# A change to a kernel

A Trainium2 kernel in Tile. Each change is traced through the code before it is run; then its result is given, and at the end why.

## The inputs

From the reference program:

~~~python
D_MODEL = 1024
BATCH = 1
SEQ = 1024
DEPTH = 2
N_MIXERS = 2
N_A = (DEPTH + N_MIXERS - 1) // N_MIXERS
N_B = DEPTH // N_MIXERS
RWKV_HEAD = 64
RWKV_HEADS = D_MODEL // RWKV_HEAD
D_DECAY_LORA = max(32, int(round(1.8 * D_MODEL ** 0.5 / 32)) * 32)
D_AAA_LORA = max(32, int(round(1.8 * D_MODEL ** 0.5 / 32)) * 32)
D_MV_LORA = max(32, int(round(1.3 * D_MODEL ** 0.5 / 32)) * 32)
D_GATE_LORA = max(32, int(round(0.6 * D_MODEL ** 0.8 / 32)) * 32)
GN_EPS = RWKV_HEAD * 1e-5
ATT_HEADS = 16
ATT_HEAD_DIM = D_MODEL // ATT_HEADS
KV_LATENT = 128
IDX_HEADS = 8
IDX_DIM = 64
TOPK_MAX = 256
TOPK_DIV = 4
Q_BLOCK = 128
DSA_PROJ = ATT_HEADS * ATT_HEAD_DIM + KV_LATENT + IDX_HEADS * IDX_DIM + IDX_DIM + IDX_HEADS
REL_BUCKETS = 32
REL_MAX_DIST = 128
FFN_HIDDEN = -(-8 * D_MODEL // (3 * 256)) * 256
DEEPNORM_ALPHA = (2 * DEPTH) ** 0.25
DEEPNORM_BETA = (8 * DEPTH) ** -0.25
LN_EPS = 1e-5
kernel_name = 'hybrid_rwkv7_dsa_deepnorm_adaln'
~~~

The reference program's inputs, by name, type and shape:

~~~text
x: float32 [1, 1024, 1024]
c: float32 [1, 1024]
ada_w: float32 [2, 1024, 6144]
ada_b: float32 [2, 6144]
ln_g: float32 [2, 2, 1024]
ln_b: float32 [2, 2, 1024]
ffn_w_in: float32 [2, 1024, 5632]
ffn_w_out: float32 [2, 2816, 1024]
rwkv_mu: float32 [1, 6, 1024]
rwkv_w_rkv: float32 [1, 3, 1024, 1024]
rwkv_w0: float32 [1, 1024]
rwkv_w1: float32 [1, 1024, 64]
rwkv_w2: float32 [1, 64, 1024]
rwkv_a0: float32 [1, 1024]
rwkv_a1: float32 [1, 1024, 64]
rwkv_a2: float32 [1, 64, 1024]
rwkv_v0: float32 [0, 1024]
rwkv_v1: float32 [0, 1024, 32]
rwkv_v2: float32 [0, 32, 1024]
rwkv_g1: float32 [1, 1024, 160]
rwkv_g2: float32 [1, 160, 1024]
rwkv_k_k: float32 [1, 1024]
rwkv_k_a: float32 [1, 1024]
rwkv_r_k: float32 [1, 16, 64]
rwkv_lnx_g: float32 [1, 1024]
rwkv_lnx_b: float32 [1, 1024]
rwkv_w_out: float32 [1, 1024, 1024]
dsa_w_in: float32 [1, 1024, 1736]
dsa_kv_norm: float32 [1, 128]
dsa_w_uk: float32 [1, 16, 64, 128]
dsa_w_uv: float32 [1, 16, 128, 64]
dsa_w_out: float32 [1, 1024, 1024]
rel_bias: float32 [32, 16]
~~~

## The kernel

This version passes the check below. Parts that the changes do not touch are left out, as marked.

~~~python
import math
from contextlib import ExitStack
import numpy as np
import concourse.bass as bass
import concourse.tile as tile
from concourse import mybir
from concourse._compat import with_exitstack
F32 = mybir.dt.float32
F32R = mybir.dt.float32r
BF16 = mybir.dt.bfloat16
I32 = mybir.dt.int32
I16 = mybir.dt.int16
AF = mybir.ActivationFunctionType
OP = mybir.AluOpType
AX = mybir.AxisListType
PSUM = bass.MemoryType.PSUM
P = 128
T = 1024
D = 1024
KT = D // P
HN = 512
NTT = HN // P
FH = 2816
FT = FH // P
KAPPA = math.exp(-0.5)
ALPHA = 4.0 ** 0.25
LN_EPS = 1e-5
GN_EPS = 64e-5
# ... lines 29 to 32 left out
C_ID, C_CEN, C_SEL, C_M, C_M64, C_RST, C_CS, C_CN, C_E4 = 0, 128, 256, 512, 768, 832, 896, 1024, 1152
C_ALL = 1153
def constants():
# ... lines 36 to 39 left out
    for ft in range(KT):
# ... lines 41 to 52 left out
    oh = np.zeros((32, 384), np.float32)
    for i in range(384):
        n = 255 - i
        if 0 <= n <= 127:
            if n < 16:
                bk = n
            else:
                bk = min(31, 16 + int(np.float32(np.log(np.float32(n / 16.0))) / math.log(8.0) * 16))
            oh[bk, i] += 1.0
            oh[31, i] -= 1.0
    return a, oh
def dap(ap, off, dims):
    return bass.AP(tensor=ap.tensor, offset=ap.offset + off, ap=[list(d) for d in dims])
@with_exitstack
# ... lines 67 to 74 stand in the diff
    cur = []
    def banks(st, name, **bufs):
        cur.append((pool(st, name, space=PSUM), bufs))
        st.callback(cur.pop)
# ... lines 79 to 84 stand in the diff
    V = nc.vector
    A = nc.scalar
    G = nc.gpsimd
    dma = nc.sync.dma_start
    def act(o, i, f=AF.Identity, **kw):
        return A.activation(o, i, f, **kw)
    lastv = [None]
    def sub(eng, lo, x, hi):
        i = eng.tensor_tensor(lo, x, hi.bitcast(F32), op=OP.subtract)
        if eng is V:
            lastv[0] = i
    def hilo(hi, lo, x, eng=G):
        V.tensor_scalar(hi, x, 1.0, None, op0=OP.mult)
        sub(eng, lo, x, hi)
    def gmul(o, x, y):
        G.tensor_tensor(o, x, y, op=OP.mult)
    cst = cp.tile([P, C_ALL], F32, name="cst")
    dma(cst, a["cst"])
    ident = cst[:, C_ID:C_ID + P]
# ... lines 104 to 106 left out
    modf = cp.tile([P, 2, 48], F32, name="modf")
# ... lines 108 to 112 left out
        r2 = p0.tile([P, P], F32, name="r2")
# ... lines 114 to 127 left out
        pt = pst()
# ... lines 129 to 133 left out
        csr = cp.tile([P, 8, 32], F32, name="csr")
        V.tensor_copy(csr, pt[:, 264:272, None].to_broadcast([P, 8, 32]))
    mu = vf[:, 0:48]
    w0, a0, kkv, kav, rkv, lxg, lxb = (vf[:, 48 + 8 * i:56 + 8 * i] for i in range(7))
    lng = lambda l, s: vf[:, NV1 + (2 * l + s) * 8:NV1 + (2 * l + s) * 8 + 8]
    lnb = lambda l, s: vf[:, NV1 + 32 + (2 * l + s) * 8:NV1 + 40 + (2 * l + s) * 8]
    adb = [vf[:, NV1 + 64:NV1 + 112], vf[:, NV1 + 112:NV1 + 160]]
# ... lines 141 to 144 left out
    ones = cp.tile([P, 1], F32, name="ones")
    V.memset(ones, 1.0)
    mhalf = cp.tile([P, 8], F32, name="mhalf")
    V.memset(mhalf, -0.5)
    low = [V, V, G]
    def wst():
        return wp.tile([P, 1024], F32, tag="wst", bufs=3, name="wst")
    def split(st, n=1024, step=512):
# ... lines 153 to 160 stand in the diff
            hi.append(h_)
            lo.append(l_)
        return hi, lo
    def wcols(w, off, ld, ncol=P):
        st = wst()
        dma(st[:, :KT * ncol].rearrange("p (k n) -> p k n", n=ncol), dap(w, off, [[ld, P], [P * ld, KT], [1, ncol]]))
        kp = 512 // ncol
        hi, lo = split(st, KT * ncol, kp * ncol)
        v = lambda t: [t[k // kp][:, k % kp * ncol:k % kp * ncol + ncol] for k in range(KT)]
        return v(hi), v(lo)
    def wrows(w, k0, nk, col, ld):
        st = wst()
        dma(st[:, :nk * 512].rearrange("p (k n) -> p k n", n=512),
            dap(w, k0 * P * ld + col, [[ld, P], [P * ld, nk], [1, 512]]))
        hi, lo = split(st, nk * 512)
        return hi, lo
    def mm3(o, lh, ll, rh, rl, first, last):
        mm(o, lh, rh, start=first, stop=False)
        mm(o, lh, rl, start=False, stop=False)
        mm(o, ll, rh, start=False, stop=last)
    bank = ["g"]
    def proj_fm(w, off, ld, xhi, xlo, ncol=P, c=slice(0, 512)):
        wh, wl = wcols(w, off, ld, ncol)
        o = psx(bank[0])
        for k in range(KT):
# ... lines 186 to 194 stand in the diff
                    dap(a["ada_w"], l * D * 6 * D + 2 * k2 * P * 6 * D + j * 512, [[6 * D, P], [P * 6 * D, 2], [1, 512]]))
                for i in range(2):
                    k = 2 * k2 + i
                    q = 32 * (k % 4)
                    mm(o[q:q + 32, :], csr[:, k, :], st[:, i * 512:i * 512 + 512], start=k < 4, stop=k >= 4,
                       skip_group_check=True)
                if k2 < 3:
# ... lines 202 to 204 left out
            mp = pst()
# ... lines 206 to 209 left out
    def take(gen, n=1000):
        for _ in range(n):
            if next(gen, gen) is gen:
                return
    es = [slice(0, 64), slice(64, 128)]
    def weave(ga, na, gb, nb):
        ia = ib = 0
        while ga or gb:
            if ga and (not gb or ia * nb <= ib * na):
                ia += 1
                ga = None if next(ga, ga) is ga else ga
# ... lines 221 to 242 stand in the diff
        r = tmp()[:48, :P]
        V.tensor_copy(r, pt[:48, :P])
        dma(modd[l], r)
    hsc = cp.tile([P, 4, 8], F32, name="hsc")
    hbi = cp.tile([P, 4, 8], F32, name="hbi")
    def hin_vec(l, s):
        i = 2 * l + s
        sh = modf[:, l, 24 * s:24 * s + 8]
        sc = modf[:, l, 24 * s + 8:24 * s + 16]
        if i == 0:
            V.tensor_scalar(hsc[:, 0, :], sc, 1.0, None, op0=OP.add)
            V.tensor_copy(hbi[:, 0, :], sh)
        else:
            pl, p_s = (i - 1) // 2, (i - 1) % 2
            V.scalar_tensor_tensor(hsc[:, i, :], sc, 1.0, lng(pl, p_s), op0=OP.add, op1=OP.mult)
            V.scalar_tensor_tensor(hbi[:, i, :], sc, 1.0, lnb(pl, p_s), op0=OP.add, op1=OP.mult)
            V.tensor_tensor(hbi[:, i, :], hbi[:, i, :], sh, op=OP.add)
# ... lines 260 to 262 left out
        st = wst()
# ... lines 264 to 270 left out
    with ExitStack() as st:
        ta = pool(st, "ada0")
        take(ada(0, 0, 4, lambda: ta.tile([P, D], F32, tag="ast", bufs=12, name="ast"),
                 lambda: ta.tile([P, 512], F32, tag="pm", bufs=2, name="pm")))
    hin_vec(0, 0)
    zd = [[tc.dram_tile([HN, D], F32, name=f"z{i}_{h}") for h in range(2)] for i in range(3)]
    bkd = [tc.dram_tile([P, KT, 2, HN], F32, name=f"bkd{h}") for h in range(2)]
    vad = [tc.dram_tile([P, 3, KT, HN], F32, name=f"var{h}") for h in range(2)]
    nsd = [tc.dram_tile([KT, P, HN], F32, name=f"nsd{h}") for h in range(2)]
    tsd = [tc.dram_tile([128, 64, 64], F32, name=f"tsd{h}") for h in range(2)]
    t1d = [tc.dram_tile([128, 32, 32], F32, name=f"t1d{h}") for h in range(2)]
    sgd = [tc.dram_tile([160, HN], F32, name=f"sgd{h}") for h in range(2)]
# ... lines 283 to 290 stand in the diff
    def head_rows_out(rows, dst):
        for q in range(4):
            for r in range(2):
                dma(dst[2 * q + 8 * r:2 * q + 8 * r + 2, :], rows[32 * q + 2 * r:32 * q + 2 * r + 2, :])
    def head_bcast(t, src, ft):
        for e in range(2):
            dma(t[64 * e:64 * e + 64, :], dap(src, (2 * ft + e) * HN, [[0, 64], [1, HN]]))
    def ptile(p1, tag="tmp", bufs=7):
# ... lines 299 to 308 left out
        for ft in range(KT):
# ... lines 310 to 313 left out
        for tt in range(NTT):
# ... lines 315 to 342 left out
        for ft in range(KT):
# ... lines 344 to 354 left out
        for src, r0, n in ((pg, 0, 128), (pg2, 128, 32)):
# ... lines 356 to 364 left out
        tmp = lambda tag="tmp", bufs=7: ptile(p1, tag, bufs)
# ... lines 366 to 403 left out
        xh, xl = mix2(1)
        low_rank_out()
        kt = []
        ss = psu()
        for ft in range(KT):
# ... lines 409 to 417 left out
        xh, xl = mix2(2)
# ... lines 419 to 421 left out
        r64 = p1.tile([P, 64], F32, tag="r64", name="r64")
        flat = lambda t: t.rearrange("a (b c) -> (a b) c", c=64)
# ... lines 424 to 428 left out
        for ft in range(KT):
# ... lines 430 to 464 left out
        xh, xl = mix2(0)
        ss = psu()
        for ft in range(KT):
# ... lines 468 to 482 left out
    def tinv_dve(hf, tp):
        for b in range(2):
            n_ = tp.tile([P, 32, 32], F32, tag="tn", name="tn")
            x_ = tp.tile([P, 32, 32], F32, tag="tx", name="tx")
# ... lines 487 to 490 left out
            for s in range(31):
                m = 31 - s
                t_ = tp.tile([P, 256], F32, tag="tt", bufs=1, name="tt")
                tv = t_[:, :m * (s + 1)].rearrange("p (t j) -> p t j", j=s + 1)
                V.tensor_tensor(tv, n_[:, s + 1:32, s, None].to_broadcast([P, m, s + 1]),
                                x_[:, s, None, 0:s + 1].to_broadcast([P, m, s + 1]), op=OP.mult)
                V.tensor_tensor(x_[:, s + 1:32, 0:s + 1], x_[:, s + 1:32, 0:s + 1], tv, op=OP.add)
                yield
            if b == 0:
                dma(t1d[hf], x_)
            xt = tp.tile([P, 32, 32], F32, tag="tn", name="tn")
# ... lines 502 to 508 stand in the diff
            uq = g * 32 + q * 8
            dma(n1[qs[q]], dap(nsd[hf], (uq % 16 * 64 + 32) * HN + uq // 16 * 64, [[HN, 32], [64 * HN, 8], [1, 32]]))
            dma(t1[qs[q]], dap(t1d[hf], uq * 1024, [[32, 32], [1024, 8], [1, 32]]))
# ... lines 512 to 522 stand in the diff
    with ExitStack() as st:
        zp = pool(st, "zp")
        zz = zp.tile([P, 1024], F32, name="zz")
        V.memset(zz, 0.0)
        for hf in range(2):
            dma(dap(tsd[hf], 32 * 64, [[4096, P], [64, 32], [1, 32]]), zz.rearrange("p (a b) -> p a b", b=32))
    with ExitStack() as st:
# ... lines 530 to 543 left out
        def between1(i):
# ... lines 545 to 551 left out
            elif i < 16:
                take(ti[1], 9)
                if i % 2 == 0:
                    tinv_merge(0, (i - 10) // 2, tpA)
            else:
                take(ti[1])
                tinv_merge(0, 3, tpA)
        take(hg[0])
        rwkv_proj(0, p1, heads[0], between0)
        take(hg[1])
# ... lines 562 to 573 stand in the diff
        if 2 * l + s == 0:
            return g, None, None
        i = 2 * l + s - 1
        lg, lb = big(), big()
        dma(lg, dap(a["ln_g"], i * D, [[0, P], [1, D]]))
        dma(lb, dap(a["ln_b"], i * D, [[0, P], [1, D]]))
        V.tensor_scalar(lg, lg, ALPHA, None, op0=OP.mult)
        V.tensor_scalar(lb, lb, ALPHA, None, op0=OP.mult)
        return g, lg, lb
    def resid(l, s, hf, tt, lnt, r=None):
        held = r is not None
        if not held:
            r = rz.tile([P, D], F32, tag="R", bufs=4, name="R")
        i = 2 * l + s
        if i == 0:
            dma(r, a["x"][0, hf * HN + tt * P:hf * HN + tt * P + P, :])
            V.tensor_scalar(r, r, ALPHA, None, op0=OP.mult)
        else:
            if not held:
                dma(r, zd[i - 1][hf][tt * P:tt * P + P, :])
            G.tensor_tensor(r, r, lnt[1], op=OP.mult)
            G.tensor_tensor(r, r, lnt[2], op=OP.add)
        return r
    def evac_y(r, o, n, lnt, tp):
        t = tp()
        V.scalar_tensor_tensor(t, lnt[0][:, n * 512:n * 512 + 512], 1.0, o, op0=OP.add, op1=OP.mult)
        V.tensor_tensor(r[:, n * 512:n * 512 + 512], r[:, n * 512:n * 512 + 512], t, op=OP.add)
    def layernorm(l, s, hf, tt, r, tp):
        st6 = tp.tile([P, 2, 6], F32, tag="st6", bufs=2, name="st6")
        for n in range(2):
            V.bn_stats(st6[:, n, :], r[:, n * 512:n * 512 + 512])
        mv = tp.tile([P, 4], F32, tag="mv", bufs=2, name="mv")
        V.bn_aggr(mv[:, 0:2], st6)
        V.tensor_scalar(mv[:, 1:2], mv[:, 1:2], LN_EPS, None, op0=OP.add)
        G.tensor_tensor(mv[:, 2:3], mv[:, 1:2], mhalf[:, 0:1], op=OP.pow)
# ... lines 609 to 615 stand in the diff
        else:
            V.tensor_tensor(r, r, fin[0], op=OP.mult)
# ... lines 618 to 800 stand in the diff
            for tt in range(NTT):
                zt.append(big())
                dma(zt[tt], zd[i - 1][hf][tt * P:tt * P + P, :])
        hi, lo = [], []
        for ft in range(KT):
# ... lines 806 to 846 stand in the diff
        with ExitStack() as st:
            tp = pool(st, f"ffn{l}{hfs[0]}")
# ... lines 849 to 856 stand in the diff
                sl = tp.tile([P, HN], F32, tag="sl", bufs=2, name="sl")
                act(sl[:, c], og[:, c], AF.Silu)
                ou = proj_fm(win, bi + FH + j * P, 2 * FH, *x, c=c)
                V.tensor_tensor(sl[:, c], sl[:, c], ou[:, c], op=OP.mult)
                hilo(h_[:, c], l_[:, c], sl[:, c], V)
            for hf in hfs:
                for g, (j0, j1) in enumerate(FG):
                    hh, hl = [], []
# ... lines 865 to 871 stand in the diff
                                    hl.append(hid())
                                gate_up(j, slice(q * 256, q * 256 + 256), hh[j], hl[j])
                                step(hl[j])
                    for j in range(j0 + len(hh), j1):
                        hh.append(hid())
# ... lines 877 to 890 stand in the diff
                    if g == 2 and hf != hfs[-1]:
# ... lines 892 to 898 stand in the diff
                            step(wl[0])
                            for i_, tt in enumerate(tts):
                                for i in range(nk):
                                    k = k2 + i
                                    mm3(o[i_], hh[k][:, tt * P:tt * P + P], hl[k][:, tt * P:tt * P + P],
                                        wh[i], wl[i], k == 0, k == j1 - j0 - 1)
                        for i_, tt in enumerate(tts):
                            evac_y(rr[tt], o[i_], n, lnt, yt)
                        if tt2 is not None and n == 1:
                            if l == 1 and tt2 == 0:
                                fin.clear()
                                for nm in ("ln_g", "ln_b"):
                                    fin.append(big())
                                    dma(fin[-1], dap(a[nm], 3 * D, [[0, P], [1, D]]))
                            for tt in tts:
                                layernorm(l, 1, hf, tt, rr[tt], tp)
# ... lines 915 to 921 stand in the diff
    rcd = [tc.dram_tile([KT, 8, P], F32, name=f"rcd{h}") for h in range(2)]
    kw = ExitStack()
    with kw:
        ak = pool(kw, "attkeep")
# ... lines 926 to 1092 left out
        def attention(hf):
            with ExitStack() as st:
# ... lines 1095 to 1111 left out
                for p in range(KT):
# ... lines 1113 to 1121 left out
                    bias = tp.tile([P, 2, 256], F32, tag="bias", bufs=2, name="bias")
                    dma(bias, dap(bsd, 2 * p * P * (BW + 1) + 127, [[BW, P], [P * (BW + 1), 2], [1, 256]]))
                    sm = tp.tile([P, 16], F32, tag="sm", bufs=2, name="sm")
                    for e in range(2):
# ... lines 1126 to 1130 left out
                        lh = tp.tile([P, HN], F32R, tag="lh", bufs=2, name="lh")
# ... lines 1132 to 1162 left out
                        for s in range(nb[3]):
# ... lines 1164 to 1171 left out
                            last = V.tensor_tensor(pl[:, sl_], pt[:, sl_], ph[:, sl_].bitcast(F32), op=OP.subtract)
# ... lines 1173 to 1185 left out
                    pt = pst()
# ... lines 1187 to 1190 left out
                    rb = tp.tile([P, 4, P], F32, tag="rb", name="rb")
                    for e in range(2):
                        dma(rb[64 * e:64 * e + 64], dap(rcd[hf], p * 8 * P + e * P, [[0, 64], [2 * P, 4], [1, P]]))
                    end = p, rb, oT
                finish(*end)
            with ExitStack() as st:
                tp = pool(st, f"atto{hf}")
# ... lines 1198 to 1204 stand in the diff
            kvn = tp.tile([P, P], F32, name="kvn")
            dma(kvn, dap(a["dsa_kv_norm"], 0, [[0, P], [1, P]]))
            kih = tp.tile([P, T], F32R, name="kih")
            kil = tp.tile([P, T], F32R, name="kil")
            bank[0] = "g"
# ... lines 1210 to 1216 left out
        bank[0] = "u"
        zt, x = attention(0)
# ... lines 1219 to 1222 left out
        zt, x = attention(1)
    ffn(1, (1,), zt, x=x)
# ... lines 1225 to 1245 left out
~~~

## The check

Each version is built for the chip and then run in the instruction-level simulator with its race detector on. The run must end, and the outputs must be finite and agree with the reference within bounds. A version can fail by a data race, a semaphore race, a deadlock, NaN or inf, wrong values, a read of memory that it has not written, or a refusal by the build. The simulator fills memory that was never written with NaN and refuses most reads of bytes that still belong to an earlier tile. Tile gives a tile its slot at its first write; tiles of one tag take their slots in the order in which the code first writes them, while other ready work may be reordered; a deadlock over slots is found when the kernel is built. The race detector takes semaphore waits and drains, with what follows from them, as order. Queue order serves between TensorE's matmuls and transposes, except in the row-tile case below; on another engine it does not order a compute instruction's write after an earlier compute instruction's read, whatever the distance. It also counts as data races, when nothing orders them, two engines on one PSUM bank and 32-partition quadrant, reads included; two matmuls from different row tiles of one tiling mode into one bank and quadrant; and two Pool instructions in which different Q7 cores both read or both write the same 16 partitions, the cores being counted from each operand's start partition. A wait on an engine's compute instruction covers its earlier compute instructions. Most reads of SBUF or PSUM bytes last written under another tensor's name are refused, padding included.

## Change 1, to the kernel above

~~~diff
--- before.py
+++ after.py
@@ -67,8 +67,10 @@
 def trunk(ctx, tc, a, out):
     nc = tc.nc
     S = ctx.enter_context
-    def pool(st, name, bufs=1, space=None):
+    def pool(st, name, bufs=1, space=None, side=None):
         kw = {} if space is None else {"space": space}
+        if side:
+            kw["side"] = side
         return st.enter_context(tc.tile_pool(name=name, bufs=bufs, reuse_waits="tile", **kw))
     cp = pool(ctx, "const")
     wp = pool(ctx, "w")
@@ -79,6 +81,7 @@
     def psx(tag):
         p, bufs = cur[-1]
         return p.tile([P, 512], F32, tag=tag, bufs=bufs[tag], name="ps" + tag)
+    duo = lambda n: [psg(), psx("x") if n and "x" in cur[-1][1] else psg()]
     psg, pst, psu = (lambda: psx("g")), (lambda: psx("t")), (lambda: psx("u"))
     quad = lambda: [psg(), psg(), psg(), psx("x")]
     mm = nc.tensor.matmul
@@ -153,8 +156,8 @@
         hi, lo = [], []
         for c in range(0, n, step):
             m = min(step, n - c)
-            h_ = wp.tile([P, 512], F32R, tag="whi", bufs=6, name="whi")
-            l_ = wp.tile([P, 512], F32R, tag="wlo", bufs=6, name="wlo")
+            h_ = wp.tile([P, 512], F32R, tag="whi", bufs=5, name="whi")
+            l_ = wp.tile([P, 512], F32R, tag="wlo", bufs=5, name="wlo")
             A.copy(h_[:, :m], st[:, c:c + m])
             sub(low[0], l_[:, :m], st[:, c:c + m], h_[:, :m])
             low.append(low.pop(0))
@@ -186,9 +189,9 @@
             mm3(o[:ncol, c], wh[k], wl[k], xhi[k][:, c], xlo[k][:, c], k == 0, k == KT - 1)
         return o
     modd = [tc.dram_tile([48, P], F32, name=f"modd{l}") for l in range(2)]
-    def ada(l, j0, j1, stage, tmp):
+    def ada(l, j0, j1, stage, tmp, tag="l"):
         for j in range(j0, j1):
-            o = psx("l")
+            o = psx(tag)
             for k2 in range(4):
                 st = stage()
                 dma(st.rearrange("p (k n) -> p k n", n=512),
@@ -221,22 +224,6 @@
             else:
                 ib += 1
                 gb = None if next(gb, gb) is gb else gb
-    def ada_v(l, j, stage, tmp):
-        acc = tmp()
-        for k2 in range(4):
-            st = stage()
-            dma(st.rearrange("p (k n) -> p k n", n=512),
-                dap(a["ada_w"], l * D * 6 * D + 2 * k2 * P * 6 * D + j * 512, [[6 * D, P], [P * 6 * D, 2], [1, 512]]))
-            for i in range(2):
-                k = 2 * k2 + i
-                if k == 0:
-                    V.tensor_scalar(acc, st[:, 0:512], csr[:, 0, 0:1], None, op0=OP.mult)
-                else:
-                    V.scalar_tensor_tensor(acc, st[:, i * 512:i * 512 + 512], csr[:, k, 0:1], acc, op0=OP.mult, op1=OP.add)
-        mp = pst()
-        for i in range(4):
-            mm(mp[:, i:i + 1], acc[:, i * P:(i + 1) * P], ones, start=i == 0, stop=True, skip_group_check=True)
-        V.tensor_tensor(modf[:, l, j * 4:j * 4 + 4], mp[:, 0:4], adb[l][:, j * 4:j * 4 + 4], op=OP.add)
     def ada_done(l, tmp):
         pt = pst()
         nc.tensor.transpose(pt[:48, :P], modf[:, l, :], ident)
@@ -283,8 +270,7 @@
     rsd = [tc.dram_tile([16, HN], F32, name=f"rsd{h}") for h in range(2)]
     ssd = [tc.dram_tile([16, HN], F32, name=f"ssd{h}") for h in range(2)]
     bod = [tc.dram_tile([16, HN], F32, name=f"bod{h}") for h in range(2)]
-    vsd = [tc.dram_tile([8, 2, HN], F32, name=f"vsd{h}") for h in range(2)]
-    vrd = [tc.dram_tile([8, 2, HN], F32, name=f"vrd{h}") for h in range(2)]
+    vrd = [tc.dram_tile([16, 256], F32, name=f"vrd{q}") for q in range(4)]
     f1 = cp.tile([P, KT, 16], F32, name="f1")
     f2 = cp.tile([P, KT, 16], F32, name="f2")
     hcar = cp.tile([P, KT], F32, name="hcar")
@@ -502,7 +488,7 @@
             V.tensor_copy(xt, x_.rearrange("p t j -> p j t"))
             dma(dap(tsd[hf], b * (32 * 64 + 32), [[4096, P], [64, 32], [1, 32]]), xt)
             yield
-    def tinv_merge(hf, g, tp):
+    def tinv_merge(hf, g, tp, tag="t"):
         n1, t1, t2 = (tp.tile([P, 8, 32], F32, tag=f"m{i}", name=f"m{i}") for i in range(3))
         qs = [slice(32 * q, 32 * q + 32) for q in range(4)]
         for q in range(4):
@@ -512,11 +498,11 @@
             dma(t2[qs[q]], dap(tsd[hf], uq * 4096 + 32 * 64 + 32, [[64, 32], [4096, 8], [1, 32]]))
         for lh in (n1, t1):
             r_ = tp.tile([P, 8, 32], F32, tag="mr", bufs=2, name="mr")
-            for q in range(4):
-                o = pst()
-                for u in range(8):
-                    mm(o[qs[q], u * 32:u * 32 + 32], lh[qs[q], u, :], t2[qs[q], u, :], start=True, stop=True)
-                A.copy(r_[qs[q]].rearrange("p a b -> p (a b)"), o[qs[q], :256])
+            o = psx(tag)
+            for u in range(8):
+                for q in range(4):
+                    mm(o[qs[q], u * 32:u * 32 + 32], lh[qs[q], u, :], t2[qs[q], u, :], start=True, stop=True, skip_group_check=True)
+            A.copy(r_.rearrange("p a b -> p (a b)"), o[:, :256])
             t2 = r_
         for q in range(4):
             dma(dap(tsd[hf], (g * 32 + q * 8) * 4096 + 32, [[64, 32], [4096, 8], [1, 32]]), r_[qs[q]])
@@ -562,12 +548,11 @@
         rwkv_proj(1, p1, heads[1], between1)
     sa.close()
     low[:] = [V, V, G]
-    banks(ctx, "psB", t=2, u=2, g=3, x=1)
+    sb = ExitStack()
+    banks(sb, "psB", t=1, u=2, g=2, b=2, c=1)
+    bank[0] = "u"
     rz = pool(ctx, "rz")
     gbp = pool(ctx, "gb")
-    hp = pool(ctx, "hin")
-    def hint():
-        return hp.tile([P, HN], F32R, tag="hin", bufs=16, name="hin")
     def ln_tiles(l, s, big):
         g = gbp.tile([P, D], F32, tag="G", name="G")
         dma(g, dap(modd[l], (24 * s + 16) * P, [[0, P], [1, D]]))
@@ -609,7 +594,7 @@
         V.scalar_tensor_tensor(mv[:, 3:4], mv[:, 0:1], -1.0, mv[:, 2:3], op0=OP.mult, op1=OP.mult)
         act(r, r, scale=mv[:, 2:3], bias=mv[:, 3:4])
         i = 2 * l + s
-        if i == 2:
+        if i == 2 or (i == 0 and hf == 0):
             pass
         elif i < 3:
             dma(zd[i][hf][tt * P:tt * P + P, :], r)
@@ -618,183 +603,34 @@
             V.tensor_tensor(r, r, fin[1], op=OP.add)
             dma(out[0, hf * HN + tt * P:hf * HN + tt * P + P, :], r)
     fin = []
-    def out_proj(w, l, s, hf, xh, xl, tp, big, yt):
-        lnt = ln_tiles(l, s, big)
-        rr = [resid(l, s, hf, tt, lnt) for tt in range(NTT)]
+    def hin_pair(i, zt, hi, lo, c0, tmp):
+        for f0 in range(0, KT, 2):
+            pt = pst()
+            for f in range(2):
+                for j in range(2):
+                    nc.tensor.transpose(pt[:, (2 * f + j) * P:(2 * f + j + 1) * P], zt[j][:, (f0 + f) * P:(f0 + f + 1) * P], ident)
+            for f in range(2):
+                ft, c, o = f0 + f, slice(c0, c0 + 256), pt[:, f * 256:f * 256 + 256]
+                t = tmp()[:, 0:256]
+                act(hi[ft][:, c], o, scale=hsc[:, i, ft:ft + 1], bias=hbi[:, i, ft:ft + 1])
+                V.tensor_scalar(t, o, hsc[:, i, ft:ft + 1], hbi[:, i, ft:ft + 1], op0=OP.mult, op1=OP.add)
+                V.tensor_tensor(lo[ft][:, c], t, hi[ft][:, c].bitcast(F32), op=OP.subtract)
+    def out_pair(w, l, s, hf, q, xh, xl, c0, lnt, rr, tp):
+        c = [slice(c0 + i * P, c0 + i * P + P) for i in range(2)]
         for n in range(2):
-            o = quad()
+            o = duo(n)
             for k2 in range(KT // 2):
                 wh, wl = wrows(w, 2 * k2, 2, n * 512, D)
-                for tt in range(NTT):
-                    for i in range(2):
-                        k = 2 * k2 + i
-                        mm3(o[tt], xh[k][:, tt * P:tt * P + P], xl[k][:, tt * P:tt * P + P], wh[i], wl[i],
-                            k == 0, k == KT - 1)
-            for tt in range(NTT):
-                evac_y(rr[tt], o[tt], n, lnt, yt)
-        for tt in range(NTT):
-            layernorm(l, s, hf, tt, rr[tt], tp)
-        return rr
-    with ExitStack() as st:
-        p2 = pool(st, "core")
-        ct = [(p2.tile([P, KT, 2, 64], F32, name=f"ctbk{i}"), p2.tile([P, KT, 64], F32, name=f"ctv{i}"),
-               p2.tile([P, 4, KT, 64], F32, name=f"ctar{i}")) for i in range(2)]
-        ttp = [p2.tile([P, KT, 2, 64], F32, name=f"ttp{i}") for i in range(2)]
-        uv = [p2.tile([P, 2, KT, 64], F32, name=f"uv{i}") for i in range(2)]
+                for i in range(2):
+                    for j in range(2):
+                        k = 2 * k2 + j
+                        mm3(o[i], xh[k][:, c[i]], xl[k][:, c[i]], wh[j], wl[j], k == 0, k == KT - 1)
+                yield
+            for i in range(2):
+                evac_y(rr[i], o[i], n, lnt, lambda: tp.tile([P, 512], F32, tag="yt", bufs=2, name="yt"))
         for i in range(2):
-            V.memset(ct[i][2][64:128, 0:2], 0.0)
-            V.memset(ct[i][2][0:64, 2:4], 0.0)
-            G.memset(ttp[i], 0.0)
-            G.memset(uv[i], 0.0)
-        s_cur = p2.tile([P, KT, 64], F32, tag="S", bufs=2, name="S")
-        V.memset(s_cur, 0.0)
-        mask2 = cst[:, None, C_M:C_M + 256].to_broadcast([P, 2, 256])
-        def load_chunk(hf, c):
-            (cbk, cv, car), tt_ = ct[c % 2], ttp[c % 2]
-            t = slice(c * 64, c * 64 + 64)
-            fl = lambda v: v.rearrange("p a f t -> p (a f) t")
-            dma(fl(cbk), fl(bkd[hf][:, :, :, t]))
-            dma(cv, vad[hf][:, 0, :, t])
-            for e in range(2):
-                dma(fl(car[64 * e:64 * e + 64, 2 * e:2 * e + 2]), fl(vad[hf][64 * e:64 * e + 64, 1:3, :, t]))
-            for e in range(2):
-                dma(tt_[64 * e:64 * e + 64, :, e, :], dap(tsd[hf], (c * 16 + e) * 4096, [[64, 64], [2 * 4096, KT], [1, 64]]))
-        def pre_chunk(hf, c):
-            (cbk, cv, car), w_ = ct[c % 2], uv[c % 2]
-            load_chunk(hf, c)
-            g1 = []
-            for p in range(0, KT, 2):
-                o = psg()
-                for i in range(2):
-                    for e in range(2):
-                        u = (2 * i + e) * P
-                        mm(o[:, u:u + P], cbk[:, p + i].rearrange("p a t -> p (a t)"),
-                           car[:, 2 * e:2 * e + 2, p + i, :], start=True, stop=True)
-                g = p2.tile([P, 2, 2, P], F32, tag="g1", bufs=5, name="g1")
-                V.tensor_tensor(g.rearrange("p a e t -> p a (e t)"), o.rearrange("p (a x) -> p a x", x=256), mask2, op=OP.mult)
-                g1.append(g)
-            bk = []
-            for p in range(0, KT, 4):
-                o = pst()
-                for i in range(4):
-                    nc.tensor.transpose(o[:, i * P:i * P + P], cbk[:, p + i].rearrange("p a t -> p (a t)"), ident)
-                b = p2.tile([P, 4, 2, 64], F32, tag="bk", bufs=4, name="bk")
-                A.copy(b.rearrange("p a e j -> p (a e j)"), o)
-                bk.append(b)
-            o = pst()
-            for p in range(KT):
-                for e in range(2):
-                    r0 = 64 * (1 - e)
-                    mm(o[r0:r0 + 64, p * 64:p * 64 + 64], cv[:, p, :], cst[:, C_CEN + 64 * e:C_CEN + 64 * e + 64],
-                       start=True, stop=True)
-            for e in range(2):
-                r0 = 64 * (1 - e)
-                A.copy(w_[r0:r0 + 64, e].rearrange("p a i -> p (a i)"), o[r0:r0 + 64, :])
-            return g1, bk
-        def chain_chunk(hf, c, s_cur, g1, bk, yq, ss):
-            (cbk, cv, car), tt_, w_ = ct[c % 2], ttp[c % 2], uv[c % 2]
-            z = psu()
-            for p in range(KT):
-                for e in range(2):
-                    r0 = 64 * e
-                    zz_ = z[r0:r0 + 64, p * 64:p * 64 + 64]
-                    mm(zz_, car[:, 2 * e, p, :], s_cur[:, p, :], start=True, stop=False)
-                    mm(zz_, g1[p // 2][:, p % 2, e, 0:64], w_[:, e, p, :], start=False, stop=True)
-            zs = p2.tile([P, KT, 64], F32, tag="zs", bufs=2, name="zs")
-            V.tensor_copy(zs.rearrange("p a i -> p (a i)"), z)
-            o = psu()
-            for p in range(KT):
-                for e in range(2):
-                    mm(o[64 * e:64 * e + 64, p * 64:p * 64 + 64], tt_[:, p, e, :], zs[:, p, :], start=True, stop=True)
-            V.tensor_copy(w_[0:64, 0].rearrange("p a i -> p (a i)"), o[0:64, :])
-            A.copy(w_[64:128, 1].rearrange("p a i -> p (a i)"), o[64:128, :])
-            gc = hf * 8 + c
-            s_new = None
-            if gc < 15:
-                o = psu()
-                for p in range(KT):
-                    for e in range(2):
-                        mm(o[64 * e:64 * e + 64, p * 64:p * 64 + 64], bk[p // 4][:, p % 4, e, :], w_[:, e, p, :], start=True, stop=True)
-                s_new = p2.tile([P, KT, 64], F32, tag="S", bufs=2, name="S")
-                fac = p2.tile([P, KT], F32, tag="fac", bufs=2, name="fac")
-                G.tensor_tensor(fac, f1[:, :, gc], f2[:, :, gc + 1], op=OP.mult)
-                V.tensor_tensor(s_new.rearrange("p a i -> p (a i)"), o, s_cur.rearrange("p a i -> p (a i)"), op=OP.add)
-                V.tensor_tensor(s_new, s_new, fac[:, :, None].to_broadcast([P, KT, 64]), op=OP.mult)
-            o = psg()
-            for p in range(KT):
-                for e in range(2):
-                    yy = o[64 * e:64 * e + 64, p * 64:p * 64 + 64]
-                    mm(yy, s_cur[:, p, :], car[:, 2 * e + 1, p, :], start=True, stop=False)
-                    mm(yy, w_[:, e, p, :], g1[p // 2][:, p % 2, e, 64:128], start=False, stop=True)
-            o3 = o.rearrange("p (a t) -> p a t", t=64)
-            c4 = c % 4
-            A.copy(yq[:, :, c4 * 64:c4 * 64 + 64], o3)
-            sq = p2.tile([P, KT, 64], F32, tag="sq", bufs=2, name="sq")
-            act(sq, o3, AF.Square)
-            mm(ss[32 * c4:32 * c4 + 32, :], cst[:, C_SEL:C_SEL + 32], sq.rearrange("p a t -> p (a t)"), start=True, stop=True,
-               skip_group_check=True)
-            return s_new
-        def post_q(hf, q, yq, ss, oh, ol):
-            rs = p2.tile([P, HN], F32, tag="rs", bufs=1, name="rs")
-            A.copy(rs, ss)
-            for c4 in range(4):
-                dma(vsd[hf][4 * q + c4], rs[32 * c4:32 * c4 + 2, :])
-            r64 = p2.tile([64, 64], F32, tag="r64", name="r64")
-            flat = lambda t: t[4 * q:4 * q + 4].rearrange("c e (b t) -> (c e b) t", t=64)
-            dma(r64, flat(vsd[hf]))
-            V.tensor_scalar(r64, r64, 1.0 / 64, GN_EPS, op0=OP.mult, op1=OP.add)
-            act(r64, r64, AF.Sqrt)
-            V.reciprocal(r64, r64)
-            dma(flat(vrd[hf]), r64)
-            t0 = q * 256
-            sg = p2.tile([P, 256], F32, tag="sg", bufs=2, name="sg")
-            sg2 = p2.tile([32, 256], F32, tag="sg2", bufs=1, name="sg2")
-            dma(sg, sgd[hf][0:128, t0:t0 + 256])
-            dma(sg2, sgd[hf][128:160, t0:t0 + 256])
-            g2 = wst()
-            dma(g2, a["rwkv_g2"][0, 0:128, :])
-            g2b = wst()
-            dma(g2b[0:32, :], a["rwkv_g2"][0, 128:160, :])
-            for ft in range(KT):
-                o = psg()[:, 0:256]
-                mm(o, g2[:, ft * P:ft * P + P], sg, start=True, stop=False)
-                mm(o, g2b[0:32, ft * P:ft * P + P], sg2, start=False, stop=True)
-                rb = p2.tile([P, 4, 64], F32, tag="rb", bufs=2, name="rb")
-                bb = p2.tile([P, 256], F32, tag="bb", bufs=2, name="bb")
-                for e in range(2):
-                    dma(rb[64 * e:64 * e + 64], dap(vrd[hf], (4 * q * 2 + e) * HN + ft * 64, [[0, 64], [2 * HN, 4], [1, 64]]))
-                    dma(bb[64 * e:64 * e + 64, :], dap(bod[hf], (2 * ft + e) * HN + t0, [[0, 64], [1, 256]]))
-                vt = p2.tile([P, 256], F32, tag="vt", bufs=2, name="vt")
-                dma(vt, vad[hf][:, 0, ft, t0:t0 + 256])
-                gmul(bb, bb, vt)
-                r2 = rb.rearrange("p a b -> p (a b)")
-                V.tensor_tensor(r2, r2, yq[:, ft, :], op=OP.mult)
-                V.scalar_tensor_tensor(r2, r2, lxg[:, ft:ft + 1], bb, op0=OP.mult, op1=OP.add)
-                V.scalar_tensor_tensor(r2, r2, lxb[:, ft:ft + 1], o, op0=OP.add, op1=OP.mult)
-                A.copy(oh[ft][:, t0:t0 + 256], r2)
-                V.tensor_tensor(ol[ft][:, t0:t0 + 256], r2, oh[ft][:, t0:t0 + 256].bitcast(F32), op=OP.subtract)
-        pend = []
-        pre = pre_chunk(0, 0)
-        for hf in range(2):
-            oh = [hint() for _ in range(KT)]
-            ol = [hint() for _ in range(KT)]
-            for q in range(2):
-                yq = p2.tile([P, KT, 256], F32, tag="yq", bufs=2, name="yq")
-                ss = psu()
-                for c in range(4 * q, 4 * q + 4):
-                    s_cur = chain_chunk(hf, c, s_cur, *pre, yq, ss)
-                    gc = hf * 8 + c + 1
-                    if gc < 16:
-                        pre = pre_chunk(gc // 8, gc % 8)
-                    if 2 <= gc < 6:
-                        tinv_merge(1, gc - 2, p2)
-                post_q(hf, q, yq, ss, oh, ol)
-            out_proj(a["rwkv_w_out"], 0, 0, hf, oh, ol, p2, None,
-                     lambda: p2.tile([P, 512], F32, tag="yt", bufs=2, name="yt"))
-    bank[0] = "u"
-    bp = pool(ctx, "big")
-    def big():
-        return bp.tile([P, D], F32, tag="z4", bufs=8, name="z4")
+            layernorm(l, s, hf, 2 * q + i, rr[i], tp)
+        yield
     def hin_prep(i, hf, zt=None):
         if zt is None:
             zt = []
@@ -806,41 +642,252 @@
             pt = pst()
             for tt in range(NTT):
                 nc.tensor.transpose(pt[:, tt * P:tt * P + P], zt[tt][:, ft * P:ft * P + P], ident)
-            t = bp.tile([P, HN], F32, tag="hf32", bufs=2, name="hf32")
+            t = hf32()
             hi.append(hint())
             lo.append(hint())
             act(hi[ft], pt, scale=hsc[:, i, ft:ft + 1], bias=hbi[:, i, ft:ft + 1])
             V.tensor_scalar(t, pt, hsc[:, i, ft:ft + 1], hbi[:, i, ft:ft + 1], op0=OP.mult, op1=OP.add)
             V.tensor_tensor(lo[ft], t, hi[ft].bitcast(F32), op=OP.subtract)
         return hi, lo
-    def hin_pair(i, q, zt, hi, lo):
-        for f0 in range(0, KT, 2):
-            pt = pst()
-            for f in range(2):
-                for j in range(2):
-                    nc.tensor.transpose(pt[:, (2 * f + j) * P:(2 * f + j + 1) * P], zt[2 * q + j][:, (f0 + f) * P:(f0 + f + 1) * P], ident)
-            for f in range(2):
-                ft, c, o = f0 + f, slice(q * 256, q * 256 + 256), pt[:, f * 256:f * 256 + 256]
-                t = bp.tile([P, HN], F32, tag="hf32", bufs=2, name="hf32")[:, 0:256]
-                act(hi[ft][:, c], o, scale=hsc[:, i, ft:ft + 1], bias=hbi[:, i, ft:ft + 1])
-                V.tensor_scalar(t, o, hsc[:, i, ft:ft + 1], hbi[:, i, ft:ft + 1], op0=OP.mult, op1=OP.add)
-                V.tensor_tensor(lo[ft][:, c], t, hi[ft][:, c].bitcast(F32), op=OP.subtract)
-    def out_pair(w, l, s, hf, q, xh, xl, lnt, rr, tp):
-        c = [slice(q * 256 + i * P, q * 256 + i * P + P) for i in range(2)]
-        for n in range(2):
-            o = [psg(), psx("gx"[n])]
-            for k2 in range(KT // 2):
-                wh, wl = wrows(w, 2 * k2, 2, n * 512, D)
+    QN = 256
+    flat = lambda v: v.rearrange("p a b -> p (a b)")
+    one = dict(start=True, stop=True, skip_group_check=True)
+    cs_ = ExitStack()
+    p2 = pool(cs_, "core", side="right")
+    ttp = [p2.tile([P, KT, 64], F32, name=f"ttp{i}") for i in range(2)]
+    uv = [p2.tile([P, 2, KT, 64], F32, name=f"uv{i}") for i in range(2)]
+    for i in range(2):
+        G.memset(uv[i], 0.0)
+    state = [p2.tile([P, KT, 64], F32, tag="S", bufs=2, name="S")]
+    V.memset(state[0], 0.0)
+    fs = ExitStack()
+    fq = pool(fs, "ffnq")
+    oq = lambda: fq.tile([P, QN], F32R, tag="oq", bufs=32, name="oq")
+    yt = lambda: fq.tile([P, 512], F32, tag="yt", bufs=2, name="yt")
+    def pre_chunk(gc, res):
+        hf, c = gc // 8, gc % 8
+        t = slice(c * 64, c * 64 + 64)
+        w_ = uv[gc % 2]
+        cbk = p2.tile([P, KT, 2, 64], F32, tag="cbk", bufs=2, name="cbk")
+        cv = p2.tile([P, KT, 64], F32, tag="cv", bufs=2, name="cv")
+        car = p2.tile([P, 2, KT, 64], F32, tag="car", bufs=2, name="car")
+        fa = lambda v: v.rearrange("p f a t -> p (f a) t")
+        dma(fa(cbk), fa(bkd[hf][:, :, :, t]))
+        dma(fa(car), fa(vad[hf][:, 1:3, :, t]))
+        dma(cv, vad[hf][:, 0, :, t])
+        for e in range(2):
+            dma(ttp[gc % 2][es[e]], dap(tsd[hf], (c * 16 + e) * 4096, [[64, 64], [2 * 4096, KT], [1, 64]]))
+        g1 = [[None, None], [None, None]]
+        bk = []
+        for h in range(2):
+            for e in range(2):
+                o = psx("b")
+                for i in range(4):
+                    p = 4 * h + i
+                    mm(o[:, i * P:i * P + P], flat(cbk[es[e], p]), car[es[e], :, p, :], **one)
+                g = p2.tile([P, 4, P], F32, tag="g1", bufs=5, name="g1")
+                m = cst[:, None, C_M + e * P:C_M + e * P + P].to_broadcast([P, 4, P])
+                V.tensor_tensor(g, o.rearrange("p (a x) -> p a x", x=P), m, op=OP.mult)
+                g1[e][h] = g
+                yield
+            o = psx("b")
+            for i in range(4):
+                nc.tensor.transpose(o[:, i * P:i * P + P], flat(cbk[:, 4 * h + i]), ident)
+            b = p2.tile([P, 4, 2, 64], F32, tag="bk", bufs=3, name="bk")
+            A.copy(b.rearrange("p a e j -> p (a e j)"), o)
+            bk.append(b)
+            yield
+        o = psx("b")
+        for p in range(KT):
+            for e in range(2):
+                mm(o[es[1 - e], p * 64:p * 64 + 64], cv[:, p, :], cst[:, C_CEN + 64 * e:C_CEN + 64 * e + 64], **one)
+        for e in range(2):
+            A.copy(flat(w_[es[1 - e], e]), o[es[1 - e], :])
+        res += [car, g1, bk]
+        yield
+    def chain_chunk(gc, res, yq, st_, nxt):
+        c = gc % 4
+        car, g1, bk = res
+        tt_, w_, s_cur = ttp[gc % 2], uv[gc % 2], state[-1]
+        psc = lambda: psx("c")
+        kw = dict(skip_group_check=True)
+        both = [(p, e, slice(p * 64, p * 64 + 64)) for p in range(KT) for e in range(2)]
+        z = psc()
+        for p, e, c_ in both:
+            mm(z[es[e], c_], car[es[e], 0, p, :], s_cur[es[e], p, :], start=True, stop=False, **kw)
+            mm(z[es[e], c_], g1[e][p // 4][:, p % 4, 0:64], w_[:, e, p, :], start=False, stop=True, **kw)
+        zs = p2.tile([P, KT, 64], F32, tag="zs", name="zs")
+        V.tensor_copy(flat(zs), z)
+        yield
+        take(nxt, 1)
+        o = psc()
+        for p, e, c_ in both:
+            mm(o[es[e], c_], tt_[es[e], p, :], zs[es[e], p, :], **one)
+        V.tensor_copy(flat(w_[0:64, 0]), o[0:64, :])
+        A.copy(flat(w_[64:128, 1]), o[64:128, :])
+        yield
+        if gc < 15:
+            o = psc()
+            for p, e, c_ in both:
+                mm(o[es[e], c_], bk[p // 4][:, p % 4, e, :], w_[:, e, p, :], **one)
+            s_new = p2.tile([P, KT, 64], F32, tag="S", bufs=2, name="S")
+            fac = p2.tile([P, KT], F32, tag="fac", bufs=2, name="fac")
+            G.tensor_tensor(fac, f1[:, :, gc], f2[:, :, gc + 1], op=OP.mult)
+            V.tensor_tensor(flat(s_new), o, flat(s_cur), op=OP.add)
+            V.tensor_tensor(s_new, s_new, fac[:, :, None].to_broadcast([P, KT, 64]), op=OP.mult)
+            state.append(s_new)
+        yield
+        o = psx("b")
+        for p, e, c_ in both:
+            mm(o[es[e], c_], s_cur[es[e], p, :], car[es[e], 1, p, :], start=True, stop=False, **kw)
+            mm(o[es[e], c_], w_[:, e, p, :], g1[e][p // 4][:, p % 4, 64:128], start=False, stop=True, **kw)
+        A.copy(yq[:, :, c * 64:c * 64 + 64], o.rearrange("p (a t) -> p a t", t=64))
+        sq = p2.tile([P, KT, 64], F32, tag="sq", name="sq")
+        act(flat(sq), o, AF.Square)
+        yield
+        take(nxt, 2)
+        yield
+        take(nxt, 2)
+        yield
+        ss = psx("b")
+        for p in range(KT):
+            mm(ss[0:64, 2 * p:2 * p + 2], sq[:, p, :], cst[:, C_SEL:C_SEL + 2], **one)
+        V.tensor_scalar(st_[:, c * 16:c * 16 + 16], ss[0:64, 0:16], 1.0 / 64, GN_EPS, op0=OP.mult, op1=OP.add)
+        take(nxt)
+        yield
+    def post(Q, yq, st_, oh, ol):
+        hf, t0 = Q // 2, Q % 2 * QN
+        act(st_, st_, AF.Sqrt)
+        V.reciprocal(st_, st_)
+        pt = psx("b")
+        for c in range(4):
+            nc.tensor.transpose(pt[0:16, c * 64:c * 64 + 64], st_[:, c * 16:c * 16 + 16], ident[0:64, 0:64])
+        vr = p2.tile([P, QN], F32, tag="vt", bufs=2, name="vt")[0:16, :]
+        A.copy(vr, pt[0:16, 0:QN])
+        dma(vrd[Q], vr)
+        sg = p2.tile([P, QN], F32, tag="sg", name="sg")
+        sg2 = p2.tile([P, QN], F32, tag="sg2", name="sg2")
+        dma(sg, sgd[hf][0:128, t0:t0 + QN])
+        for q in range(4):
+            dma(sg2[32 * q:32 * q + 32, :], sgd[hf][128:160, t0:t0 + QN])
+        g2b = p2.tile([P, 256], F32, tag="g2b", name="g2b")
+        dma(g2b, dap(a["rwkv_g2"], 128 * D, [[256, 4], [D, 32], [1, 256]]))
+        yield
+        for ft in range(KT):
+            r2 = p2.tile([P, QN], F32, tag="rb", bufs=2, name="rb")
+            bb = p2.tile([P, QN], F32, tag="bb", bufs=2, name="bb")
+            for e in range(2):
+                dma(r2[es[e], :], dap(vrd[Q], (2 * ft + e) * QN, [[0, 64], [1, QN]]))
+                dma(bb[es[e], :], dap(bod[hf], (2 * ft + e) * HN + t0, [[0, 64], [1, QN]]))
+            vt = p2.tile([P, QN], F32, tag="vt", bufs=2, name="vt")
+            dma(vt, vad[hf][:, 0, ft, t0:t0 + QN])
+            o = psx("b")[:, 0:QN]
+            if ft % 2 == 0:
+                g2 = p2.tile([P, 256], F32, tag="g2", name="g2")
+                dma(g2, a["rwkv_g2"][0, 0:128, ft * P:ft * P + 256])
+            mm(o, g2[:, ft % 2 * P:ft % 2 * P + P], sg, start=True, stop=False)
+            q = slice(ft // 2 * 32, ft // 2 * 32 + 32)
+            mm(o, g2b[q, ft % 2 * P:ft % 2 * P + P], sg2[q, :], start=False, stop=True)
+            gmul(bb, bb, vt)
+            V.tensor_tensor(r2, r2, yq[:, ft, :], op=OP.mult)
+            V.scalar_tensor_tensor(r2, r2, lxg[:, ft:ft + 1], bb, op0=OP.mult, op1=OP.add)
+            V.scalar_tensor_tensor(r2, r2, lxb[:, ft:ft + 1], o, op0=OP.add, op1=OP.mult)
+            oh.append(oq())
+            ol.append(oq())
+            A.copy(oh[ft], r2)
+            sub(G, ol[ft], r2, oh[ft])
+            yield
+    def core(Q, oh, ol):
+        yq = p2.tile([P, KT, QN], F32, tag="yq", name="yq")
+        st_ = p2.tile([64, 64], F32, tag="st", name="st_")
+        for gc in range(4 * Q, 4 * Q + 4):
+            if 4 <= gc < 8:
+                tinv_merge(1, gc - 4, p2, "b")
+            r2 = []
+            for _ in chain_chunk(gc, nxt0.pop(), yq, st_, pre_chunk(gc + 1, r2) if gc < 15 else iter(())):
+                yield
+            nxt0.append(r2)
+        for _ in post(Q, yq, st_, oh, ol):
+            yield
+    FQ = ((0, 6), (6, 12), (12, 17), (17, 22))
+    def gate_up(l, j, x, c, h_, l_, tp, lo, n=512):
+        og = proj_fm(a["ffn_w_in"], l * D * 2 * FH + j * P, 2 * FH, *x, c=c)
+        sl = tp.tile([P, n], F32, tag="sl", bufs=2, name="sl")
+        act(sl[:, c], og[:, c], AF.Silu)
+        yield
+        ou = proj_fm(a["ffn_w_in"], l * D * 2 * FH + FH + j * P, 2 * FH, *x, c=c)
+        V.tensor_tensor(sl[:, c], sl[:, c], ou[:, c], op=OP.mult)
+        hilo(h_[:, c], l_[:, c], sl[:, c], lo)
+        yield
+    def ffn_quarter(Q, x, rr, lnt, groups):
+        for g in groups:
+            j0, j1 = FQ[g]
+            hh, hl = [], []
+            if g == 0:
+                hin_pair(1, rr, *x, 0, lambda: fq.tile([P, QN], F32, tag="hf", bufs=1, name="hf"))
+            for j in range(j0, j1):
+                for t in (hh, hl):
+                    t.append(fq.tile([P, QN], F32R, tag="hid", bufs=12, name="hid"))
+                for _ in gate_up(0, j, x, slice(0, QN), hh[-1], hl[-1], fq, G, QN):
+                    yield
+            if g == 0:
                 for i in range(2):
-                    for j in range(2):
-                        k = 2 * k2 + j
-                        mm3(o[i], xh[k][:, c[i]], xl[k][:, c[i]], wh[j], wl[j], k == 0, k == KT - 1)
+                    resid(0, 1, 0, 2 * Q + i, lnt, rr[i])
+            for n in range(2):
+                o = duo(n)
+                for k2 in range(0, j1 - j0, 2):
+                    nk = min(2, j1 - j0 - k2)
+                    wh, wl = wrows(a["ffn_w_out"], j0 + k2, nk, n * 512, D)
+                    for i in range(2):
+                        for j in range(nk):
+                            k = k2 + j
+                            mm3(o[i], hh[k][:, i * P:i * P + P], hl[k][:, i * P:i * P + P], wh[j], wl[j], k == 0, k == j1 - j0 - 1)
+                    yield
+                for i in range(2):
+                    evac_y(rr[i], o[i], n, lnt, yt)
+        if groups[-1] == 3:
+            for i in range(2):
+                layernorm(0, 1, 0, 2 * Q + i, rr[i], fq)
+            yield
+    lnt0 = fq.tile([P, D], F32, name="gate0"), None, None
+    dma(lnt0[0], dap(modd[0], 16 * P, [[0, P], [1, D]]))
+    lnt1 = [fq.tile([P, D], F32, name=f"lnt{i}") for i in range(3)]
+    for t, v, o in ((lnt1[0], modd[0], 40 * P), (lnt1[1], a["ln_g"], 0), (lnt1[2], a["ln_b"], 0)):
+        dma(t, dap(v, o, [[0, P], [1, D]]))
+    for t in lnt1[1:]:
+        V.tensor_scalar(t, t, ALPHA, None, op0=OP.mult)
+    x_ = [([], []) for Q in range(4)]
+    rr_ = {}
+    def rwkv_out(Q):
+        rr_[Q] = [resid(0, 0, Q // 2, 2 * (Q % 2) + i, lnt0, None if Q < 2 else big()) for i in range(2)]
+        return out_pair(a["rwkv_w_out"], 0, 0, Q // 2, Q % 2, *x_[Q], 0, lnt0, rr_[Q], fq)
+    def chain(*gens):
+        for g in gens:
+            for _ in g():
                 yield
-            for i in range(2):
-                evac_y(rr[2 * q + i], o[i], n, lnt, lambda: tp.tile([P, 512], F32, tag="yt", bufs=2, name="yt"))
-        for i in range(2):
-            layernorm(l, s, hf, 2 * q + i, rr[2 * q + i], tp)
-        yield
+    nxt0 = [[]]
+    take(pre_chunk(0, nxt0[0]))
+    weave(core(0, *x_[0]), 29, ada(1, 0, 12, wst, yt, "g"), 48)
+    ada_done(1, yt)
+    hin_vec(1, 0)
+    hin_vec(1, 1)
+    weave(chain(*[lambda Q=Q: core(Q, *x_[Q]) for Q in (1, 2, 3)]), 87,
+          chain(lambda: rwkv_out(0), lambda: ffn_quarter(0, x_[0], rr_[0], lnt1, (0, 1, 2, 3)), lambda: rwkv_out(1),
+                lambda: ffn_quarter(1, x_[1], rr_[1], lnt1, (0, 1))), 140)
+    cs_.close()
+    hp = pool(ctx, "hin", side="right")
+    bp = pool(ctx, "big", side="right")
+    big = lambda: bp.tile([P, D], F32, tag="z4", bufs=8, name="z4")
+    hint = lambda: hp.tile([P, HN], F32R, tag="hin", bufs=16, name="hin")
+    hf32 = lambda: bp.tile([P, HN], F32, tag="hf32", bufs=2, name="hf32")
+    take(rwkv_out(2))
+    take(rwkv_out(3))
+    take(ffn_quarter(1, x_[1], rr_[1], lnt1, (2,)))
+    x = hin_prep(1, 1)
+    take(ffn_quarter(1, x_[1], rr_[1], lnt1, (3,)))
+    fs.close()
+    sb.close()
+    banks(ctx, "psC", t=2, u=2, g=3, x=1)
     FG = ((0, 8), (8, 15), (15, 22))
     NPAIR = 5
     def ffn(l, hfs, zt=None, step=lambda gate: None, x=None):
@@ -849,8 +896,8 @@
             yt = lambda: tp.tile([P, 512], F32, tag="yt", bufs=2, name="yt")
             win, wo = a["ffn_w_in"], a["ffn_w_out"]
             bi, bo_ = l * D * 2 * FH, l * FH * D
-            pairs = x is not None
-            if not pairs:
+            pairs = x is not None and zt is not None
+            if x is None:
                 x = hin_prep(2 * l + 1, hfs[0], zt)
             def gate_up(j, c, h_, l_):
                 og = proj_fm(win, bi + j * P, 2 * FH, *x, c=c)
@@ -865,7 +912,7 @@
                     hid = lambda: tp.tile([P, HN], F32R, tag="hid", bufs=16, name="hid")
                     if g == 0 and pairs:
                         for q in range(2):
-                            hin_pair(2 * l + 1, q, zt, *x)
+                            hin_pair(2 * l + 1, zt[2 * q:2 * q + 2], *x, q * 256, hf32)
                             for j in range(NPAIR):
                                 if q == 0:
                                     hh.append(hid())
@@ -877,14 +924,6 @@
                         hl.append(hid())
                         gate_up(j, slice(0, HN), hh[-1], hl[-1])
                         step(hl[-1])
-                        if l == 0 and hf == 0 and j < 20 and j % 2 == 0:
-                            ada_v(1, j // 2, big, yt)
-                        if l == 0 and hf == 1 and j < 4 and j % 2 == 0:
-                            ada_v(1, 10 + j // 2, big, yt)
-                        if l == 0 and hf == 1 and j == 6:
-                            ada_done(1, yt)
-                            hin_vec(1, 0)
-                            hin_vec(1, 1)
                     if g == 0:
                         lnt = ln_tiles(l, 1, big)
                         rr = [resid(l, 1, hf, tt, lnt, zt and zt[tt]) for tt in range(NTT)]
@@ -892,7 +931,7 @@
                         x = hin_prep(2 * l + 1, hf + 1)
                     for tt2, n in ([(None, 0), (None, 1)] if g < 2 or l == 0 else [(0, 0), (0, 1), (1, 0), (1, 1)]):
                         tts = range(NTT) if tt2 is None else range(2 * tt2, 2 * tt2 + 2)
-                        o = quad() if tt2 is None else [psg(), psx("gx"[n])]
+                        o = quad() if tt2 is None else duo(n)
                         for k2 in range(0, j1 - j0, 2):
                             nk = min(2, j1 - j0 - k2)
                             wh, wl = wrows(wo, j0 + k2, nk, bo_ + n * 512, D)
@@ -915,7 +954,7 @@
                 if l == 0:
                     for tt in range(NTT):
                         layernorm(l, 1, hf, tt, rr[tt], tp)
-    ffn(0, (0, 1))
+    ffn(0, (1,), x=x)
     LDW = 1736
     win = a["dsa_w_in"]
     qd = [tc.dram_tile([KT, P, HN], F32, name=f"qd{h}") for h in range(2)]
@@ -1198,7 +1237,7 @@
                 lnt = ln_tiles(1, 0, big)
                 rr = [resid(1, 0, hf, tt, lnt) for tt in range(NTT)]
                 for q in range(2):
-                    take(out_pair(a["dsa_w_out"], 1, 0, hf, q, oh, ol, lnt, rr, tp))
+                    take(out_pair(a["dsa_w_out"], 1, 0, hf, q, oh, ol, q * 256, lnt, rr[2 * q:2 * q + 2], tp))
                 return rr, (oh, ol)
         with ExitStack() as st:
             tp = pool(st, "dsaproj")
~~~

### Trace

1. Hunks, in order.
- `pool` gains `side`. `duo(n)` gives two `g` banks, or `g` and `x`. `whi`/`wlo` go from 6 to 5 slots.
- `ada` takes a bank tag; `ada_v` is removed.
- `vsd` goes; `vrd` becomes four [16,256] DRAM tiles.
- `tinv_merge` uses one bank for four 32x32 tiles.
- `psB` becomes t1 u2 g2 b2 c1, closed by `sb`; `psC` follows with t2 u2 g3 x1.
- `zd[0][0]` is no longer written.
- `out_proj` and the old core are replaced by generators over 256-token quarters, with pools `core` (right) and `ffnq`; `hin` and `big` open later on the right.
- `ffn` for layer 0 keeps only hf 1. Attention's `out_pair` call passes `q*256` and an `rr` slice.

2. Banks: 1+2+2+2+1 = 8 and 2+2+3+1 = 8. Under psB, `duo` finds no `x` and takes both `g` slots. Under psC, n=0 takes two `g` and n=1 takes `g` and `x`. The pool is entered before `st.callback(cur.pop)`, so `sb.close()` pops `cur` first. This holds.

3. `tinv_merge`: do row tiles meet in a quadrant? Tile q reads rows 32q and writes `o[qs[q]]`, so each row tile owns one quadrant of the bank. The copy reads 256 columns, all written by u=0..7. No meeting.

4. `pre_chunk`: `cbk[es[e], p]` has K=64 and M=128, so it writes all four quadrants from row tile 64e. Do e=0 and e=1 share a bank? Each e takes a fresh `psx("b")`, and a reused slot waits for the mask multiply or the copy on another engine. That wait orders them.

5. `chain_chunk`, z: `car[es[e],0,p,:]` (K=64, rows 64e) writes `z[es[e]]`, then a K=128 matmul adds to it. Row tile 0 reaches quadrants 0-1 only and row tile 64 reaches 2-3 only; the K=128 matmul is another tiling mode. As the Trainium skill's PSUM page says, a first-matmul flag clears bits for the bank and the written quadrants, not data. Each pair completes before the next `start=True`, so sums survive. `ttp`, `s_cur` and `car` without zero padding give the same 64-row products as the padded forms.

6. Does `w_[:, e, p, :]` read unwritten halves? `G.memset(uv[i], 0.0)` fills them for chunks 0 and 1; later they hold the values of two chunks back, multiplied through the same mask as in the old code. Indices `gc % 2` and `c % 2` agree.

7. Norm statistics: `ss[0:64, 2p:2p+2]` for p=0..7 fills 16 columns, read as `[0:64,0:16]`. Four transposes of [64,16] fill `pt[0:16,0:256]`. Row 2p+e of `vrd[Q]` is what `(2*ft+e)*QN` reads. Written before read.

8. `post` matmuls: `g2b[q]` and `sg2[q]` start at 0, 32, 64, 96 together. `g2b` partition 32q+r holds columns 256q.. of row 128+r; ft=5 gives q=2 and half 1, that is columns 640..767, which is right. The DMA's destination is [128,256] and its source pattern is [4,32,256]. Are unequal shapes accepted? The element counts match (32768 each), and the source is in DRAM, where later dims may step freely. Matmuls of the old code already pair [128,128] with [.,2,64], but no printed DMA does so. This stays a residual doubt, as the Trainium skill does not say.

9. Generator counts. `chain_chunk` yields 7 times, so a core yields 28+9 = 37, against the 29 given to `weave`. Does `rwkv_out(1)` start before `x_[1]` is filled? It starts after 9+69 = 78 steps of the other side, when the core side has taken about 78*87/140 = 48 steps, above 37. `core(0)` ends in the first weave. `pre_chunk` yields 7 times and the last `take(nxt)` drains it, so `r2` is full. Filled in time.

10. Slots of `oq`: 32, at 16 a quarter. Quarter 2 waits for `x_[0]`, last read in `ffn_quarter(0)`, which does not depend on it. Quarter 3 is the risk: `x_[1]` lives until group 3, traced after `rwkv_out(3)`, which reads `x_[3]` and takes `whi` slots earlier. Is that a cycle? `x_[2]` also frees 16 slots once `rwkv_out(2)` has finished its matmuls. Its `rr` tiles sit in `big`, over `core` memory that quarter 3 may hold. But `evac_y` first writes `t` from `o` into two `yt` slots, and that alone frees the two `g` banks. The n=1 matmuls then run, `x_[2]` is released and quarter 3 proceeds. No cycle.

11. Other tags: `g1` 5 slots, 4 per chunk plus one taken after z; the rest come after the y matmuls. `bk` 3: the old pair is read before the new pair needs slots. `hid` 12 = 6x2. `R` 4 = `rr_[0]` and `rr_[1]`. `big` 8 = 4 `rr` + 4 `zt`. `whi` 5 against 2 per call; users in the left-out projection code are not printed.

12. Space in the core phase, per partition. `core`: ttp 4096, uv 8192, S 4096, cbk 8192, cv 4096, car 8192, g1 10240, bk 6144, zs and sq 4096, yq 8192, vt/rb/bb 6144, sg/sg2/g2b/g2 4096, merge tiles 5120, small 320; 81216. `ffnq`: 32768+4096+1024+12288+2048+4096+12288+about 250 = 68858. `w` 32768, `rz` 16384, `gb` 4096, constants about 8.5 KB. The sum is about 211.8 KB against about 212,800 bytes. It fits by about 1 KB; a few constants are in left-out lines, so the margin is thin and not settled.

13. Dataflow: `zd[0][0]` had only layer 0's hf 0 as its printed reader, and that now uses `rr` in place. `layernorm(0,0,1,..)` still writes `zd[0][1]`, read by `hin_prep(1,1)` and `resid`. `lnt1` uses offsets 40P, 0, 0, as `ln_tiles(0,1)` does. `ada(1,..)` fills `modf[:,1]`, then `ada_done` and `hin_vec` follow before layer 1.

14. Weighing: no race, stale read or wrong index was found. The riskiest accesses are the 64-row matmuls into shared banks, closed by `z[es[e], c_]` keeping each row tile in its own quadrants. What remains is refusal at build, over space or the `g2b` DMA shape, then a slot deadlock. The forecast is a pass.

Verdict before the run: it passes the check (chance of passing: 71 in 100).

### Result

The version passed the check.

## Why change 1 passed

A near version deadlocked:

~~~text
DeadlockException: Deadlock detected!
Tile car_5344 (needed by I-5346, InstDMACopy from kernel.py::676) is waiting for a slot of tag 'car' (without tag= or offset=, a tile's tag is its name) of pool 'core' (bufs=2); all of that tag's slots are held by car_4988, car_5103.
Tile bb_6119 (needed by I-6121, InstDMACopy from kernel.py::779) is waiting for a slot of tag 'bb' (without tag= or offset=, a tile's tag is its name) of pool 'core' (bufs=2); all of that tag's slots are held by bb_6054, bb_6092.
[cut]
~~~

From that version to this one:

~~~diff
--- before.py
+++ after.py
@@ -720,5 +720,5 @@
         V.tensor_copy(flat(zs), z)
         yield
-        take(nxt, 2)
+        take(nxt, 1)
         o = psc()
         for p, e, c_ in both:
@@ -727,5 +727,4 @@
         A.copy(flat(w_[64:128, 1]), o[64:128, :])
         yield
-        take(nxt, 1)
         if gc < 15:
             o = psc()
@@ -739,5 +738,4 @@
             state.append(s_new)
         yield
-        take(nxt, 2)
         o = psx("b")
         for p, e, c_ in both:
@@ -748,9 +746,13 @@
         act(flat(sq), o, AF.Square)
         yield
-        take(nxt)
+        take(nxt, 2)
+        yield
+        take(nxt, 2)
+        yield
         ss = psx("b")
         for p in range(KT):
             mm(ss[0:64, 2 * p:2 * p + 2], sq[:, p, :], cst[:, C_SEL:C_SEL + 2], **one)
         V.tensor_scalar(st_[:, c * 16:c * 16 + 16], ss[0:64, 0:16], 1.0 / 64, GN_EPS, op0=OP.mult, op1=OP.add)
+        take(nxt)
         yield
     def post(Q, yq, st_, oh, ol):
~~~

The fragile place is the rotation of `g1` (5 slots) against the `b` banks (2) while `pre_chunk` of the next chunk runs inside `chain_chunk`. A chunk's four `g1` tiles live until its y matmuls read `g1[e][p // 4][:, p % 4, 64:128]`. Only one new `g1` fits before them, which is what `take(nxt, 1)` after z makes. The next is made after y has been traced, so its slot waits only for earlier code.

The near version used `take(nxt, 2)` there: a sixth `g1` must wait for y, and its matmul result stays in a `b` bank. `take(nxt, 1)` then only made a `bk` in the other bank. The following `take(nxt, 2)`, still before y, made the seventh and eighth: the seventh's result holds the second bank and the eighth needs a third. The `psx("b")` of y comes after them in the tag's order, so y never gets a bank and no `g1` is freed.

The message names `car` and `bb`, not `g1` or `b`, and is cut. Likely these are followers: `car` is read by y, and `post` comes later. The deciding rule, first writes of one tag in code order, comes from the stated check. The build finds this deadlock, so no program reaches a chip.

The trace in hindsight. The forecast was right. Step 11 decided it, in one line: "4 per chunk plus one taken after z; the rest come after the y matmuls". That is the order that separates the two versions. It did not follow the two `b` banks that close the cycle. Recounted: 7 yields per `pre_chunk` and per `chain_chunk`, 37 per core, 78 steps before `rwkv_out(1)`, 81216 bytes for `core`. The pass settles the build doubts of steps 8, 10 and 12: the [128,256] destination with a [4,32,256] source is accepted, the space suffices, and the `oq` slots form no cycle. Step 12 rested partly on left-out constants; step 11 left `whi` users in unprinted code open.

To carry over. When a generator for the next chunk is advanced inside the current one, count at each advance the live tiles of every tag against its slots, and check that no new tile or PSUM bank is queued ahead of the reader that must free it where that reader itself has to wait behind it, as y did for its `b` bank.
